# A change to a kernel

A Trainium2 kernel in Tile for eight cores. Each change is traced through the code before it is run; then its result is given, and at the end why.

## The inputs

From the reference program:

~~~python
D_MODEL = 1024
BATCH = 1
SEQ = 256
DEPTH = 2
N_META = 16
MIX_WIDTH = 512
N_BRANCH = 3
N_Q_HEADS = 8
N_KV_HEADS = 2
HEAD_DIM = 64
Q_GROUP = N_Q_HEADS // N_KV_HEADS
WINDOW = 128
BLOCK = 128
ROPE_THETA = 10000.0
SSM_GROUP_SIZE = 16
SSM_GROUPS = MIX_WIDTH // SSM_GROUP_SIZE
SSM_STATE = 64
DT_MIN = 1e-3
DT_MAX = 1e-1
POOL_WINDOWS = (2, 4, 8, 16)
POOL_GROUP = MIX_WIDTH // len(POOL_WINDOWS)
D_FF = 4 * D_MODEL
EPS = 1e-6
NEG_INF = -1e30
Q_W = N_Q_HEADS * HEAD_DIM
KV_W = N_KV_HEADS * HEAD_DIM
OFF_Q = 0
OFF_K = OFF_Q + Q_W
OFF_V = OFF_K + KV_W
OFF_SSM = OFF_V + KV_W
OFF_POOL = OFF_SSM + MIX_WIDTH
OFF_GATE = OFF_POOL + MIX_WIDTH
D_IN = OFF_GATE + N_BRANCH * D_MODEL
kernel_name = "hybrid_gated_swa_s5_pool_encoder"
~~~

The reference program's inputs, by name, type and shape, before any split over the cores:

~~~text
x: bfloat16 [1, 256, 1024]
meta_tokens: bfloat16 [16, 1024]
norm_mix: bfloat16 [2, 1024]
w_in: bfloat16 [2, 1024, 4864]
attn_sink: bfloat16 [2, 8]
ssm_lam_re: bfloat16 [2, 2, 32, 64]
ssm_lam_im: bfloat16 [2, 2, 32, 64]
ssm_log_dt: bfloat16 [2, 2, 32]
ssm_b_re: bfloat16 [2, 2, 32, 64, 16]
ssm_b_im: bfloat16 [2, 2, 32, 64, 16]
ssm_c_re: bfloat16 [2, 2, 32, 16, 64]
ssm_c_im: bfloat16 [2, 2, 32, 16, 64]
ssm_d: bfloat16 [2, 512]
ssm_glu_w: bfloat16 [2, 512, 512]
ssm_glu_b: bfloat16 [2, 512]
pool_w: bfloat16 [2, 4, 128, 128]
pool_scale: bfloat16 [2, 512]
w_branch: bfloat16 [2, 3, 512, 1024]
w_out: bfloat16 [2, 1024, 1024]
norm_mlp: bfloat16 [2, 1024]
w_up: bfloat16 [2, 1024, 4096]
w_down: bfloat16 [2, 4096, 1024]
norm_final: bfloat16 [1024]
~~~

## The kernel

This version passes the check below. Parts that the changes do not touch are left out, as marked.

~~~python
import numpy as np
import ml_dtypes
import concourse.bass as bass
from concourse import mybir
BF = mybir.dt.bfloat16
F32 = mybir.dt.float32
ALU = mybir.AluOpType
ACT = mybir.ActivationFunctionType
AX = mybir.AxisListType
D = 1024
L = 272
NTOK = 256
# ... lines 13 to 15 left out
CH = 34
T = 8
EPS = 1e-6
MAGIC = 12582912.0
def input_shard_spec():
    A = ("core_a", "core_b", "hbm")
    return {
# ... lines 23 to 37 left out
        "w_out": (None, None, A),
        "w_up": (None, None, A),
        "w_down": (None, None, A),
# ... lines 41 to 48 stand in the diff
    bwd = list(range(8, -1, -1)) + [0] + [1, 8]
    c0 = np.zeros((128, 64 + NP), np.float32)
# ... lines 51 to 54 left out
    ang = np.arange(L)[None, :] * inv[:, None]
    cos, sin = np.cos(ang), np.sin(ang)
    c64 = np.concatenate([cos, cos])
# ... lines 58 to 64 stand in the diff
        q = q0 + np.arange(128)
        ok = (np.abs(q[:, None] - k[None, :]) <= 128) | (k[None, :] < NM)
        mask[:, i, 1:] = np.where(ok, 0.0, -1e30)
    pb = np.zeros((8, 128, 3, L), np.float32)
    t = np.arange(L)
    s = np.arange(384)
    for r in range(8):
# ... lines 72 to 74 left out
        B = ((s[:, None] >= lo[None]) & (s[:, None] < hi[None])) / (hi - lo)[None].astype(np.float64)
        B = B - (s[:, None] == t[None])
        pb[r] = B.reshape(3, 128, L).transpose(1, 0, 2)
    return c0, rope.astype(bf), mask.astype(bf), pb.astype(bf)
def kernel(tc, ins, outs):
# ... lines 80 to 92 left out
    ):
        hg = [sb.tile([128, 8, L], BF, name="hg")] * 2
        sg = [sb.tile([8, 384], BF, name=f"sg{l}") for l in range(2)]
        yg = [[sb.tile([128, 4, L], BF, name=f"yg{c}") for c in range(3)]] * 2
# ... lines 97 to 103 left out
        A_ = nc.scalar
        c0 = sb.tile([128, 64 + NP], F32, name="c0")
        ident = c0[:, 0:64].bitcast(BF)
        idb = ident
        kvc = c0[:, 64:64 + 8 * NK].rearrange("p (a k) -> p a k", k=NK)
        stepc = c0[:, 64 + 8 * NK:]
        rope = sb.tile([128, 2, L], BF, name="rope")
        mask = sb.tile([128, 5, 273], BF, name="mask")
        pb = sb.tile([128, 3, L], BF, name="pb")
        xt = sb.tile([128, 2, 128], BF, name="xt")
# ... lines 114 to 116 left out
        ones = sb.tile([128, 128], BF, name="ones")
        Zs = sb.tile([64, 4, 240], BF, name="Zs")
# ... lines 119 to 141 stand in the diff
        for ci, nm in enumerate(("ssm_c_re", "ssm_c_im")):
            nc.gpsimd.dma_start(out=cnat[:, :, ci, :], in_=ins[nm].rearrange("l d g p n -> (d g p) l n"))
# ... lines 144 to 154 stand in the diff
        def load(dst, src):
            nc.sync.dma_start(out=dst, in_=src)
        def load_proj(l):
            w = W[l]
            wi = ins["w_in"][l].rearrange("(p j) n -> p j n", j=8)
            kv = (pid // 4) * 64
            load(w["U"][:], wi[:, :, bass.ds(pid * 64 + OFF_SSM, 64)])
            load(w["A"][:, :, 0:64], wi[:, :, bass.ds(pid * 64, 64)])
            load(w["A"][:, :, 64:128], wi[:, :, bass.ds(kv + OFF_K, 64)])
            if l == 0:
                load(rope[:], rope_d[:, :, :])
            load(w["VP"][:, :, 0:64], wi[:, :, bass.ds(kv + OFF_V, 64)])
            load(w["VP"][:, :, 64:128], wi[:, :, bass.ds(pid * 64 + OFF_POOL, 64)])
            if l == 0:
                load(dcol[:], ins["ssm_d"].rearrange("l (g p) -> p (l g)", p=16))
                load(skb[:], ins["attn_sink"].rearrange("l o -> o l").partition_broadcast(128).rearrange("p o l -> p (o l)"))
                load(mask[:, 0:3], mask_d[:, 0:3, :])
# ... lines 172 to 186 stand in the diff
            load(w["out"][:], ins["w_out"][l].rearrange("(p j) n -> p j n", j=8))
            if l == 0:
# ... lines 189 to 193 left out
        def load_dn(l, hf):
            gate(W[l]["dn"][0:1, 4 * hf, 0, 0:1])
# ... lines 196 to 201 stand in the diff
            v.memset(sg[l][:, L:], 1.0)
        X = sb.tile([128, 2, 4, CH + 1], BF, name="X")
# ... lines 204 to 206 left out
        def mm(out, lhsT, rhs, start, stop, skip=False):
            nc.tensor.matmul(out, lhsT, rhs, start=start, stop=stop, skip_group_check=skip)
        def warm(src, n):
            wp = pacc.tile([128, 512], F32, name="wp", tag="acc")
            for _ in range(n):
# ... lines 212 to 288 stand in the diff
            e.memset(d0[:, :, :, 0:1], 0.0)
            SSM[l]["d0"] = d0
# ... lines 291 to 311 stand in the diff
            def k1(t_):
                return t_[:, :, 10:11].rearrange("p a b -> p (a b)")
            nre = sb.tile([128, 8], F32, name="nre")
            fre = sb.tile([128, 8], F32, name="fre")
            fim = sb.tile([128, 8], F32, name="fim")
# ... lines 317 to 326 stand in the diff
            v.tensor_tensor(fim[:], fim[:], den[:], ALU.mult)
            bbb = [sb.tile([128, 8, 16], BF, name=f"bbb{c}") for c in range(2)]
# ... lines 329 to 336 left out
            v.tensor_tensor(bbb[1][:], tb[2][:], tb[3][:], ALU.add)
            R["bbb"] = bbb
# ... lines 339 to 350 stand in the diff
            id5 = ident.rearrange("k (d q g p) -> k g d q p", d=2, q=2, g=2)
            for g2 in range(2):
                for c in range(2):
                    mm(ctp[g2 * 64:(g2 + 1) * 64, c].rearrange("n (d q) p -> n d q p", d=2),
                       cnat[:, l, c, :], id5[:, g2], True, True)
            ct = sb.tile([128, 2, 4, 16], BF, name="ct", tag="ct")
            ctn = sb.tile([128, 4, 16], BF, name="ctn", tag="ctn")
            A_.copy(ct[:], ctp[:])
            A_.mul(ctn[:], ctp[:, 1], -1.0)
            SSM[l]["ct"] = (ct[:, 0], ct[:, 1], ctn[:])
# ... lines 361 to 366 left out
        def emit_G(l, c, e, nm):
            S = SSM[l]
            if "G" not in S:
                S["G"] = [sb.tile([128, 4, 10, 16], BF, name=f"G{i}", tag=f"G{i}") for i in range(2)]
            E, (c0_, c1_, cn) = S["E"], S["ct"]
            sh = [128, 4, 10, 16]
            if c == 0:
                combine(e, S["G"][0], E[0][:], E[1][:], c0_, c1_, ALU.subtract, 10, sh, nm)
            else:
                combine(e, S["G"][1], E[0][:], E[1][:], cn, c0_, ALU.subtract, 10, sh, nm)
        def emit_H(l):
            S = SSM[l]
            H = [sb.tile([128, 4, 8, 16], BF, name=f"H{i}", tag=f"H{i}") for i in range(2)]
            S["H"] = H
            sh = [128, 4, 8, 16]
# ... lines 382 to 385 left out
        def emit_m1(l):
            S = SSM[l]
            m1p = pt.tile([128, 4, 2, 128], BF, name="m1p", tag="pt")
            for c in range(2):
# ... lines 390 to 396 stand in the diff
                            dcol[:, l * 4:l * 4 + 4].unsqueeze(2).to_broadcast([16, 4, 16]), ALU.mult)
            SSM[l]["dd"] = dd
        def emit_taps(l):
            S = SSM[l]
            bbb, Gt, dd, c0_ = R["bbb"], S["G"], S["dd"], l * 4
            tap = sb.tile([16, 4, 240], BF, name="tap", tag="tap")
            tps = [ps.tile([16, 2, 240], F32, name=f"tp{gg}", tag="tb" if gg else "mm", **({"bufs": 1} if gg else {}))
                   for gg in range(2)]
            for q in range(2):
                for d in range(2):
                    for c in range(2):
                        for gg in range(2):
                            rows = slice(gg * 64, gg * 64 + 64)
                            cols = slice(112, 240) if d == 0 else slice(0, 128)
                            mm(tps[gg][:, q, cols], bbb[c][rows, c0_ + 2 * d + q, :],
                               Gt[c][rows, 2 * d + q, 1:9, :].rearrange("p a b -> p (a b)"),
                               start=(d == 0 and c == 0 and q == 0), stop=False, skip=True)
            for gg in range(2):
# ... lines 415 to 451 stand in the diff
                sem = cc.sems[si[0]]
                si[0] += 1
                inc = cc.remote_dma_broadcast_einops(dst, src, remote_sem=sem, repeat=pat,
                                                      sizes={"j": dst.shape[1]} if " j " in pat else None)
                cc.wait_inc(sem, inc, acquire=[dst])
            def send_h(hf, gain, dst, nm, n):
                hb = sb.tile([128, L], BF, name="hb" + nm, tag="hb")
# ... lines 459 to 470 left out
            alloc_weights(1)
            load_proj(0)
# ... lines 473 to 521 stand in the diff
                    mm(rp[:, 0:CH], ow[:, 112 - 16 * s:240 - 16 * s], sg[l][:, s:L:8], s == 0, s == 7)
                mm(rp[:, CH:CH + L], ones[0:8, :], sg[l][:, 0:L], True, True)
                for i in range(3):
                    mm(rp[:, CH + L + i:CH + L + i + 1], sg[l][:, i * 128:(i + 1) * 128], ones[0:8, 0:1], True, True)
                rl = sb.tile([128, NR], F32, name="rl", tag="rl")
# ... lines 527 to 564 stand in the diff
                        q = sgm % 2
                        for g2 in range(2):
                            rhs = U[:, q * 2 + g2, :]
# ... lines 568 to 576 stand in the diff
                v.tensor_tensor(T1[:], Sp[:], S["cos"], ALU.mult)
# ... lines 578 to 585 stand in the diff
                v.tensor_tensor_scan(fl(Z), fl(S["d0"]), fl(Wt), 0.0, ALU.mult, ALU.add)
                T3 = sb.tile(sh, BF, name="T3", tag="T1")
                T4 = sb.tile(sh, BF, name="T4", tag="T2")
# ... lines 589 to 596 stand in the diff
                        mm(Yp[g2][:, q], S["KT"][:, 2 * q + g2], U[:, 2 * q + g2, :], q == 0, False, skip=True)
                for q in range(2):
                    for d in range(2):
                        for c in range(2):
                            for g2 in range(2):
# ... lines 602 to 605 left out
                                mm(Yp[g2][:, q], S["G"][c][rows, sgm, k0:k0 + 8, :].rearrange("p a b -> p (a b)"), rhs,
                                   False, q == 1 and d == 1 and c == 1, skip=True)
                zc = sb.tile([128, 4, CH], BF, name="zc", tag="zc")
# ... lines 609 to 622 stand in the diff
                        mm(zp[:, t::8], Fs[:, t, 48 - 16 * g:112 - 16 * g], zc[:, g, :],
                           t == 0 and g == 0, t == 7 and g == 3, skip=True)
                zT = sb.tile([64, L], BF, name="zT", tag="zT")
# ... lines 626 to 655 stand in the diff
                    gp = ps.tile([128, L], F32, name="g_ps", tag="mm")
                    for j in range(8):
                        mm(gp[:, 0:n], w["Gt"][:, c, j, :], HG[:, j, t0:L], j == 0, j == 7)
                    gs = sb.tile([128, L], F32, name=f"gs{c}", tag=f"gm{c}")
                    v.tensor_tensor(gs[:, 0:n], gp[:, 0:n], rbc[:, t0:L], ALU.mult)
# ... lines 661 to 684 stand in the diff
                    mm(op[:, 0:n], vp[0:nk, kk, 0:64], pts[0:nk, kk, 0:n], kk == 0, kk == 2)
# ... lines 686 to 693 stand in the diff
                    gp = ps.tile([128, L], F32, name="gl_ps", tag="mm")
# ... lines 695 to 700 left out
                def branch(c, rhs, wt):
                    bp = ps.tile([128, L], F32, name="br_ps", tag="mm")
                    for j in range(4):
                        mm(bp[:, 0:n], wt[:, j, :], rhs[:, j, 0:n], j == 0, j == 3)
# ... lines 705 to 710 stand in the diff
                m0 = branch(0, yg[l][0], w["br"][:, 0])
# ... lines 712 to 725 left out
                hb = send_h(hm[:, 0:n], gcol[:, 2 + l:3 + l], hmg[l][:, :, 0:n], f"m{l}", n)
# ... lines 727 to 740 left out
                def up_chunk(jj):
# ... lines 742 to 746 left out
                    aa = sb.tile([128, L], BF, name=f"aa{jj}", tag=f"aa{jj}")
# ... lines 748 to 750 left out
                if l == 0:
                    emit_rang(1)
# ... lines 753 to 759 stand in the diff
                    r2 = sb.tile([128, L], F32, name="r2", tag="sinr")
                    A_.activation(r2l[:], r2p[:], ACT.Ln, scale=1.0 / D)
                    A_.activation(r2[:], r2l[:], ACT.Exp, scale=-1.0)
# ... lines 763 to 779 stand in the diff
                    v.tensor_tensor(h[:], dm[:], hm[:], ALU.add)
                    hb = send_h(h[:], gcol[:, 1:2], hg[1][:], "1", L)
                    send_ss(h[:], sg[1][:, 0:L], "1", L)
# ... lines 783 to 789 stand in the diff
                    r2p = ps.tile([128, 2], F32, name="r2p", tag="mm")
# ... lines 791 to 812 left out
                    v.tensor_reduce(sst[:], fin[:, :, 256:258].rearrange("p r t -> p t r"), axis=AX.X, op=ALU.add)
                    v.tensor_scalar(sst[:], sst[:], 1.0 / D, EPS, ALU.mult, ALU.add)
# ... lines 815 to 820 stand in the diff
~~~

## The check

Each version is built for the chip and then run in the instruction-level simulator with its race detector on. The run must end, and the outputs must be finite and agree with the reference within bounds. A version can fail by a data race, a semaphore race, a deadlock, NaN or inf, wrong values, a read of memory that it has not written, or a refusal by the build. The simulator fills memory that was never written with NaN and refuses most reads of bytes that still belong to an earlier tile. Tile gives a tile its slot at its first write; tiles of one tag take their slots in the order in which the code first writes them, while other ready work may be reordered; a deadlock over slots is found when the kernel is built.

## Change 1, to the kernel above

~~~diff
--- before.py
+++ after.py
@@ -41,8 +41,7 @@
     }
 NK = 12
 NP = 8 * NK + CH
-TW = 128
-M_ALL = 3 * 273
+TWO_PI = 6.28318
 def _constants():
     bf = ml_dtypes.bfloat16
     fwd = [0] + list(range(9)) + [1, 8]
@@ -58,7 +57,7 @@
     s64 = np.concatenate([-sin, sin])
     rope = np.zeros((128, 2, L), np.float32)
     rope[:, 0] = np.concatenate([c64 * 0.125, c64])
-    rope[:, 1] = np.concatenate([s64 * 0.125, s64])
+    rope[:, 1] = np.concatenate([-s64 * 0.125, -s64])
     mask = np.zeros((128, 5, 273), np.float32)
     k = np.arange(L)
     for i, q0 in enumerate((0, 128, 256, 16, 144)):
@@ -119,23 +118,24 @@
         Fs = sb.tile([128, 8, 112], BF, name="Fs")
         ow = sb.tile([8, 240], BF, name="ow")
         idf = sb.tile([128, 128], F32, name="idf")
-        lamr = sb.tile([128, 8], BF, name="lamr")
-        lami = sb.tile([128, 8], BF, name="lami")
-        ldt = sb.tile([128, 8], BF, name="ldt")
+        lam = sb.tile([16, 3, 64], BF, name="lam")
+        ldn = sb.tile([16, 1], BF, name="ldn")
+        lams = sb.tile([128, 2, 8], F32, name="lams")
+        lamr, lami = lams[:, 0], lams[:, 1]
+        perm = sb.tile([128, 128], BF, name="perm")
+        hpi = sb.tile([128, 1], F32, name="hpi")
         bre = sb.tile([128, 8, 16], BF, name="bre")
         bim = sb.tile([128, 8, 16], BF, name="bim")
         cnat = sb.tile([128, 2, 2, 64], BF, name="cnat")
         dcol = sb.tile([16, 8], BF, name="dcol")
         skb = sb.tile([128, 2], BF, name="skb")
-        A_.dma_start(out=xt[:], in_=ins["x"][0].rearrange("(i p) c -> p i c", p=128))
+        nc.sync.dma_start(out=xt[:], in_=ins["x"][0].rearrange("(i p) c -> p i c", p=128))
+        A_.dma_start(out=ldn[:], in_=ins["ssm_log_dt"].rearrange("l d g -> (l d g)").unsqueeze(1))
         nc.sync.dma_start(out=c0[:], in_=c0_d[:, :])
-        for g in range(2):
-            A_.dma_start(out=ldt[g * 64:(g + 1) * 64, :],
-                         in_=ins["ssm_log_dt"].rearrange("l d (q g) -> g (l d q)", q=2)[g:g + 1, :].partition_broadcast(64))
+        A_.dma_start(out=lam[:, 0, :], in_=ins["ssm_lam_re"].rearrange("l d g n -> (l d g) n"))
+        A_.dma_start(out=lam[:, 1, :], in_=ins["ssm_lam_im"].rearrange("l d g n -> (l d g) n"))
         nc.sync.dma_start(out=mt[:], in_=ins["meta_tokens"][:, :])
-        A_.dma_start(out=lami[:], in_=ins["ssm_lam_im"].rearrange("l d (q g) n -> (g n) (l d q)", q=2))
         nc.sync.dma_start(out=gcol[:, 0:2], in_=ins["norm_mix"].rearrange("l p -> p l"))
-        A_.dma_start(out=lamr[:], in_=ins["ssm_lam_re"].rearrange("l d (q g) n -> (g n) (l d q)", q=2))
         pid = nc.sync.partition_id()
         nc.gpsimd.dma_start(out=bre[:], in_=ins["ssm_b_re"].rearrange("l d (q g) n p -> (g n) (l d q) p", q=2))
         nc.gpsimd.dma_start(out=bim[:], in_=ins["ssm_b_im"].rearrange("l d (q g) n p -> (g n) (l d q) p", q=2))
@@ -144,11 +144,11 @@
         W = {}
         def alloc_weights(l):
             w = {}
-            for nm, shape in (("U", [128, 8, 64]), ("A", [128, 8, 128]), ("B", [128, 8, 128]), ("VP", [128, 8, 128]),
+            for nm, shape in (("U", [128, 8, 64]), ("A", [128, 8, 128]), ("VP", [128, 8, 128]),
                               ("Gt", [128, 3, 8, 128]), ("b2", [128, 4, 128]), ("pw", [128, 4, 128]), ("psc", [128, 4]),
                               ("br", [128, 2, 4, 128]), ("glu", [128, 4, 512]), ("gb", [128, 4]), ("out", [128, 8, 128]),
                               ("up", [128, 8, 512]), ("dn", [128, 8, 4, 128]), ("br2", [128, 4, 128])):
-                w[nm] = sb.tile(shape, BF, name=f"w{nm}{l}", tag=f"w{nm}" if nm in ("b2", "pw", "B", "br2") else f"w{nm}{l}")
+                w[nm] = sb.tile(shape, BF, name=f"w{nm}{l}", tag=f"w{nm}" if nm in ("b2", "pw", "br2") else f"w{nm}{l}")
             W[l] = w
         def gate(ap):
             v.memset(ap, 0.0)
@@ -172,15 +172,18 @@
                 load(pb[:], pb_d[bass.ds(pid, 1), :, :, :].rearrange("o p i t -> (o p) i t"))
             else:
                 load(mask[:, 3:5], mask_d[:, 3:5, :])
+        def load_pw(l):
+            w = W[l]
+            load(w["pw"][:], ins["pool_w"][l].rearrange("g p n -> p g n"))
+            load(w["b2"][:], ins["w_branch"][l, 2].rearrange("(g p) n -> p g n", p=128))
+            load(w["psc"][:], ins["pool_scale"][l].rearrange("(g p) -> p g", p=128))
         def load_mix(l):
             w = W[l]
             wi = ins["w_in"][l].rearrange("(p j) n -> p j n", j=8)
-            for c in (2, 0, 1):
+            for c in (2, 1, 0):
                 load(w["Gt"][:, c], wi[:, :, bass.ds(pid * 128 + (OFF_GATE + c * D), 128)])
-                if c == 2:
-                    load(w["pw"][:], ins["pool_w"][l].rearrange("g p n -> p g n"))
-                    load(w["b2"][:], ins["w_branch"][l, 2].rearrange("(g p) n -> p g n", p=128))
-                    load(w["psc"][:], ins["pool_scale"][l].rearrange("(g p) -> p g", p=128))
+                if c == 2 and l == 0:
+                    load_pw(l)
             load(w["gb"][:], ins["ssm_glu_b"][l].rearrange("(p j) -> p j", j=4))
             load(w["glu"][:], ins["ssm_glu_w"][l].rearrange("(p j) n -> p j n", j=4))
             load(w["br"][:], ins["w_branch"][l, 0:2].rearrange("c (p j) n -> p c j n", j=4))
@@ -196,6 +199,7 @@
             load(W[l]["dn"][:, 4 * hf:4 * hf + 4],
                  ins["w_down"][l].rearrange("(r p j) n -> p r j n", r=8, j=4)[:, 4 * hf:4 * hf + 4])
         v.memset(ones[:], 1.0)
+        v.memset(hpi[:], float(np.pi / 2))
         v.memset(ow[:], 0.0)
         v.memset(ow[:, 112:128], 1.0)
         for l in range(2):
@@ -212,77 +216,66 @@
                 mm(wp[:, 0:src.shape[-1]], ones[:], src, True, True, skip=True)
         def preload(name):
             A_.preload_act_table_set(name)
-        PI2_HI = float(np.float32(6.28125))
-        PI2_LO = float(np.float32(2 * np.pi - 6.28125))
-        def reduce_angle(x, shape, nm):
-            n = sb.tile(shape, F32, name=nm + "_n")
-            v.tensor_scalar(n[:], x[:], float(1 / (2 * np.pi)), MAGIC, ALU.mult, ALU.add)
-            v.tensor_scalar(n[:], n[:], MAGIC, None, ALU.subtract)
-            v.scalar_tensor_tensor(x[:], n[:], -PI2_HI, x[:], ALU.mult, ALU.add)
-            v.scalar_tensor_tensor(x[:], n[:], -PI2_LO, x[:], ALU.mult, ALU.add)
         R = {}
+        def fold_turns(e, x, shape, nm):
+            n = sb.tile(shape, F32, name=nm + "_n", tag=nm + "_n")
+            e.tensor_scalar(n[:], x[:], MAGIC, MAGIC, ALU.add, ALU.subtract)
+            e.tensor_tensor(x[:], x[:], n[:], ALU.subtract)
+        def emit_lam():
+            v.tensor_copy(lam[:, 2, :], ldn[:, 0:1].to_broadcast([16, 64]))
+            lamp = ps.tile([128, 3, 8], F32, name="lamp", tag="mm")
+            for ci in (2, 0, 1):
+                for g2 in range(2):
+                    mm(lamp[g2 * 64:(g2 + 1) * 64, ci, :], lam[:, ci, :], ident[0:16, g2:16:2], True, True, skip=True)
+            R["lamp"] = lamp
         def emit_dt():
+            lamp = R["lamp"]
             dt_ = sb.tile([128, 8], F32, name="dt_")
             a_ = sb.tile([128, 8], F32, name="a_")
             th = sb.tile([128, 8], F32, name="th")
-            A_.activation(dt_[:], ldt[:], ACT.Exp)
-            v.tensor_tensor(th[:], lami[:], dt_[:], ALU.mult)
-            v.tensor_tensor(a_[:], lamr[:], dt_[:], ALU.mult)
-            reduce_angle(v, th, [128, 8], "th")
-            R.update(th=th, a=a_)
-        def reduce_angle(eng, x, shape, nm):
-            n = sb.tile(shape, F32, name=nm + "_n", tag=nm + "_n")
-            eng.tensor_scalar(n[:], x[:], float(1 / (2 * np.pi)), MAGIC, ALU.mult, ALU.add)
-            eng.tensor_scalar(n[:], n[:], MAGIC, None, ALU.subtract)
-            eng.scalar_tensor_tensor(x[:], n[:], -PI2_HI, x[:], ALU.mult, ALU.add)
-            eng.scalar_tensor_tensor(x[:], n[:], -PI2_LO, x[:], ALU.mult, ALU.add)
+            A_.activation(dt_[:], lamp[:, 2], ACT.Exp)
+            v.tensor_tensor(a_[:], lamp[:, 0], dt_[:], ALU.mult)
+            v.scalar_tensor_tensor(th[:], lamp[:, 1], float(1 / (2 * np.pi)), dt_[:], ALU.mult, ALU.mult)
+            sh = [128, 8, NK]
+            ka = sb.tile(sh, F32, name="ka")
+            v.tensor_tensor(ka[:], a_[:].unsqueeze(2).to_broadcast(sh), kvc, ALU.mult)
+            fold_turns(v, th, [128, 8], "th")
+            mag = sb.tile(sh, F32, name="mag")
+            A_.activation(mag[:], ka[:], ACT.Exp)
+            R.update(th=th, mag=mag)
         def emit_angles():
             sh = [128, 8, NK]
-            ka = sb.tile(sh, F32, name="ka")
             ang = sb.tile(sh, F32, name="ang")
-            v.tensor_tensor(ka[:], R["a"][:].unsqueeze(2).to_broadcast(sh), kvc, ALU.mult)
-            mag = sb.tile(sh, F32, name="mag")
-            A_.activation(mag[:], ka[:], ACT.Exp)
-            preload("silu_and_others")
             v.tensor_tensor(ang[:], R["th"][:].unsqueeze(2).to_broadcast(sh), kvc, ALU.mult)
-            reduce_angle(v, ang, sh, "ang")
-            v.tensor_scalar(ang[:], ang[:], 3.14159, -3.14159, ALU.min, ALU.max)
+            fold_turns(v, ang, sh, "ang")
+            R["ang"] = ang
+        def sin_cos(x, sn, cs, ab):
+            A_.activation(ab, x, ACT.Abs)
+            A_.activation(sn, x, ACT.Sin, scale=TWO_PI)
+            A_.activation(cs, ab, ACT.Sin, scale=-TWO_PI, bias=hpi[:])
+        def emit_sins():
+            sh = [128, 8, NK]
+            ab = sb.tile(sh, F32, name="ab")
             sn = sb.tile(sh, F32, name="sn")
-            s2 = sb.tile(sh, F32, name="s2")
-            A_.activation(s2[:], ang[:], ACT.Sin, scale=0.5)
-            A_.activation(sn[:], ang[:], ACT.Sin)
-            R.update(mag=mag, sn=sn, s2=s2)
+            cs = sb.tile(sh, F32, name="cs")
+            sin_cos(R["ang"][:], sn[:], cs[:], ab[:])
+            R.update(sn=sn, cs=cs)
         def emit_rang(l):
             sh = [128, 4, CH]
             rang = sb.tile(sh, F32, name="rang", tag="rang")
             nc.gpsimd.tensor_tensor(rang[:], R["th"][:, l * 4:l * 4 + 4].unsqueeze(2).to_broadcast(sh),
                                     stepc.unsqueeze(1).to_broadcast(sh), ALU.mult)
-            n = sb.tile(sh, F32, name="rang_n", tag="rang_n")
-            g = nc.gpsimd
-            g.tensor_scalar(n[:], rang[:], float(1 / (2 * np.pi)), MAGIC, ALU.mult, ALU.add)
-            g.tensor_scalar(n[:], n[:], MAGIC, PI2_HI, ALU.subtract, ALU.mult)
-            g.tensor_tensor(rang[:], rang[:], n[:], ALU.subtract)
-            g.tensor_scalar(n[:], n[:], float(PI2_LO / PI2_HI), None, ALU.mult)
-            g.tensor_tensor(rang[:], rang[:], n[:], ALU.subtract)
-            g.tensor_scalar(rang[:], rang[:], 3.14159, -3.14159, ALU.min, ALU.max)
+            fold_turns(nc.gpsimd, rang, sh, "rang")
             R[f"rang{l}"] = rang
-        def emit_rot_sin(l):
-            rsn = sb.tile([128, 4, CH], F32, name="rsn", tag="rsn")
-            rs2 = sb.tile([128, 4, CH], F32, name="rs2", tag="rs2")
-            A_.activation(rsn[:], R[f"rang{l}"][:], ACT.Sin)
-            A_.activation(rs2[:], R[f"rang{l}"][:], ACT.Sin, scale=0.5)
-            R[f"rsn{l}"], R[f"rs2{l}"] = rsn, rs2
-        def emit_rot(l, e):
-            S = SSM[l]
-            rsn, rs2 = R[f"rsn{l}"], R[f"rs2{l}"]
+        def emit_rot(l):
+            rang = R[f"rang{l}"]
+            rab = sb.tile([128, 4, CH], F32, name="rab", tag="rab")
             rcs = sb.tile([128, 4, CH], BF, name="rcs", tag="rcs")
             rsin = sb.tile([128, 2, 4, CH], BF, name="rsin", tag="rsin")
-            e.tensor_tensor(rs2[:], rs2[:], rs2[:], ALU.mult)
-            e.tensor_scalar(rcs[:], rs2[:], -2.0, 1.0, ALU.mult, ALU.add)
-            e.tensor_scalar(rsin[:, 0], rsn[:], -1.0, None, ALU.mult)
-            e.tensor_copy(rsin[:, 1], rsn[:])
-            S["cos"] = rcs[:].unsqueeze(1).to_broadcast([128, 2, 4, CH])
-            S["sin"] = rsin
+            sin_cos(rang[:], rsin[:, 1], rcs[:], rab[:])
+            A_.activation(rsin[:, 0], rang[:], ACT.Sin, scale=-TWO_PI)
+            SSM[l]["cos"] = rcs[:].unsqueeze(1).to_broadcast([128, 2, 4, CH])
+            SSM[l]["sin"] = rsin
         def emit_d0(l, e):
             d0 = sb.tile([128, 2, 4, CH], F32, name="rd0", tag="rd0")
             e.tensor_copy(d0[:], R["mag"][:, l * 4:l * 4 + 4, 11:12].unsqueeze(1).to_broadcast([128, 2, 4, CH]))
@@ -291,21 +284,18 @@
         def emit_den():
             den = sb.tile([128, 8], F32, name="den")
             tmp8 = sb.tile([128, 8], F32, name="tmp8")
-            v.tensor_tensor(den[:], lamr[:], lamr[:], ALU.mult)
-            v.tensor_tensor(tmp8[:], lami[:], lami[:], ALU.mult)
+            v.tensor_copy(lams[:], R["lamp"][:, 0:2])
+            v.tensor_tensor(den[:], lamr, lamr, ALU.mult)
+            v.tensor_tensor(tmp8[:], lami, lami, ALU.mult)
             v.tensor_tensor(den[:], den[:], tmp8[:], ALU.add)
             v.reciprocal(den[:], den[:])
             R["den"] = den
         def emit_powers():
             sh = [128, 8, NK]
-            cs = sb.tile(sh, F32, name="cs")
             pr = sb.tile(sh, F32, name="pr")
             pi = sb.tile(sh, F32, name="pi")
-            s2, mag = R["s2"], R["mag"]
-            v.tensor_tensor(s2[:], s2[:], s2[:], ALU.mult)
-            v.tensor_tensor(pi[:], mag[:], R["sn"][:], ALU.mult)
-            v.tensor_scalar(cs[:], s2[:], -2.0, 1.0, ALU.mult, ALU.add)
-            v.tensor_tensor(pr[:], mag[:], cs[:], ALU.mult)
+            v.tensor_tensor(pi[:], R["mag"][:], R["sn"][:], ALU.mult)
+            v.tensor_tensor(pr[:], R["mag"][:], R["cs"][:], ALU.mult)
             R.update(pr=pr, pi=pi)
         def emit_bbar():
             pr, pi, den = R["pr"], R["pi"], R["den"]
@@ -317,10 +307,10 @@
             tmp8 = sb.tile([128, 8], F32, name="tmp8b")
             tmp9 = sb.tile([128, 8], F32, name="tmp9b")
             v.tensor_scalar(nre[:], k1(pr), -1.0, None, ALU.add)
-            v.tensor_tensor(tmp8[:], k1(pi), lami[:], ALU.mult)
-            v.tensor_tensor(fim[:], k1(pi), lamr[:], ALU.mult)
-            v.tensor_tensor(fre[:], nre[:], lamr[:], ALU.mult)
-            v.tensor_tensor(tmp9[:], nre[:], lami[:], ALU.mult)
+            v.tensor_tensor(tmp8[:], k1(pi), lami, ALU.mult)
+            v.tensor_tensor(fim[:], k1(pi), lamr, ALU.mult)
+            v.tensor_tensor(fre[:], nre[:], lamr, ALU.mult)
+            v.tensor_tensor(tmp9[:], nre[:], lami, ALU.mult)
             v.tensor_tensor(fre[:], fre[:], tmp8[:], ALU.add)
             v.tensor_tensor(fim[:], fim[:], tmp9[:], ALU.subtract)
             v.tensor_tensor(fre[:], fre[:], den[:], ALU.mult)
@@ -339,12 +329,8 @@
         SSM = [{}, {}]
         def emit_E(l):
             E = [sb.tile([128, 4, 10, 16], BF, name=f"E{c}", tag=f"E{c}") for c in range(2)]
-            for c, src in enumerate((R["pr"], R["pi"])):
-                sb_ = src[:, l * 4:l * 4 + 4, 0:10].unsqueeze(3).to_broadcast([128, 4, 10, 16])
-                if c == 0:
-                    A_.copy(E[c][:], sb_)
-                else:
-                    v.tensor_copy(E[c][:], sb_)
+            for c, src in ((1, R["pi"]), (0, R["pr"])):
+                A_.copy(E[c][:], src[:, l * 4:l * 4 + 4, 0:10].unsqueeze(3).to_broadcast([128, 4, 10, 16]))
             SSM[l]["E"] = E
         def emit_ct(l):
             ctp = ps.tile([128, 2, 4, 16], F32, name="ctp", tag="tb", bufs=1)
@@ -390,7 +376,8 @@
                 for sgm in range(4):
                     nc.tensor.transpose(m1p[:, sgm, c], S["H"][c][:, sgm].rearrange("p a b -> p (a b)"), idb)
             S["M1"] = sb.tile([128, 4, 2, 128], BF, name="M1", tag="M1")
-            A_.copy(S["M1"][:], m1p[:])
+            A_.copy(S["M1"][:, 0:2], m1p[:, 0:2])
+            v.tensor_copy(S["M1"][:, 2:4], m1p[:, 2:4])
         def emit_dd(l):
             dd = sb.tile([16, 4, 16], BF, name="dd", tag="dd")
             v.tensor_tensor(dd[:], ident[0:16, 0:16].unsqueeze(1).to_broadcast([16, 4, 16]),
@@ -415,37 +402,31 @@
                 for q in range(2):
                     mm(tps[gg][:, q, 112:128], dd[:, q * 2 + gg, :], ident[0:16, 0:16], start=False, stop=(q == 1), skip=True)
             A_.copy(tap[:, 0::2], tps[0][:])
-            v.tensor_copy(tap[:, 1::2], tps[1][:])
+            A_.copy(tap[:, 1::2], tps[1][:])
             S["tap"] = tap
         def emit_kt(l):
             S = SSM[l]
             ktp = ps.tile([128, 4, 128], F32, name="ktp", tag="tb", bufs=1)
-            for g in range(4):
-                for s in range(8):
-                    mm(ktp[:, g], Zs[0:16, 0, 112 - 16 * s:240 - 16 * s],
-                       S["tap"][:, g, (7 - s) * 16:(7 - s) * 16 + 128], start=(s == 0), stop=(s == 7))
+            for s in range(8):
+                mm(ktp[:], Zs[0:16, 0, 112 - 16 * s:240 - 16 * s],
+                   S["tap"][:, :, (7 - s) * 16:(7 - s) * 16 + 128], start=(s == 0), stop=(s == 7))
             S["KT"] = sb.tile([128, 4, 128], BF, name="KT", tag="KT")
             A_.copy(S["KT"][:], ktp[:])
-        def half_swap(l, e):
-            w = W[l]
-            e.tensor_copy(w["B"][:].rearrange("p j (a h d) -> p (j a) h d", a=2, h=2),
-                          w["A"][:].rearrange("p j (a h d) -> p (j a) h d", a=2, h=2)[:, :, ::-1, :])
         def pool_weights(l):
             w = W[l]
             pwp = pt.tile([128, 4, 128], BF, name="pwp", tag="pt")
             for g in range(4):
                 nc.tensor.transpose(pwp[:, g], w["pw"][:, g], idb)
             pwt = sb.tile([128, 4, 128], BF, name="pwt", tag="pwt")
-            A_.copy(pwt[:], pwp[:])
-            b2s = sb.tile([128, 4, 128], BF, name="b2s", tag="b2s")
-            nc.gpsimd.tensor_tensor(b2s[:], w["b2"][:], w["psc"][:].unsqueeze(2).to_broadcast([128, 4, 128]), ALU.mult)
+            pscf = sb.tile([128, 4], F32, name="pscf", tag="pscf")
+            A_.copy(pscf[:], w["psc"][:])
+            for g in range(4):
+                A_.activation(pwt[:, g], pwp[:, g], ACT.Copy, scale=pscf[:, g:g + 1])
             w2p = ps.tile([128, 4, 128], F32, name="w2p", tag="tb", bufs=1)
             for j in range(4):
                 for g in range(4):
-                    mm(w2p[g * 32:(g + 1) * 32, j], pwt[:, g, j::4], b2s[:, g], start=True, stop=True)
+                    mm(w2p[g * 32:(g + 1) * 32, j], pwt[:, g, j::4], w["b2"][:, g], start=True, stop=True)
             A_.copy(w["br2"][:], w2p[:])
-            w["gbh"] = sb.tile([128, 4], F32, name="wgbh", tag="wgbh")
-            v.tensor_scalar(w["gbh"][:], w["gb"][:], 0.5, None, ALU.mult)
         with tc.collective(replica_groups=G8, shared_outs=shared, sems=25) as cc:
             si = [0]
             def gather(dst, src, pat):
@@ -473,49 +454,50 @@
             load_mix(0)
             preload("natural_log_exp_and_others")
             warm(ones[:], 16)
+            emit_lam()
             hps = pt.tile([128, L], BF, name="hps", tag="pt")
             nc.tensor.transpose(hps[:, 0:16], mt[:], ident[0:16, 0:16])
             for i in range(2):
                 nc.tensor.transpose(hps[:, 16 + i * 128:144 + i * 128], xt[:, i, :], idb)
+            emit_dt()
+            preload("silu_and_others")
             hb = send_h(hps[:], gcol[:, 0:1], hg[0][:], "0", L)
-            emit_dt()
-            emit_ct(0)
-            warm(hb[:], 4)
             emit_angles()
             send_ss(hps[:], sg[0][:, 0:L], "0", L)
+            emit_rang(0)
+            emit_d0(0, nc.gpsimd)
+            emit_ct(0)
             h = sb.tile([128, L], F32, name="h_in", tag="hA")
-            A_.copy(h[:], hps[:])
-            emit_rang(0)
+            emit_sins()
             emit_den()
-            emit_d0(0, v)
             v.tensor_copy(Zs[:, :, 112:128], ident[0:64, 0:64].rearrange("k (g p) -> k g p", g=4))
             v.tensor_copy(Fs[:, :, 48:64], ident.rearrange("k (g p) -> k g p", g=8))
+            warm(hb[:], 9)
             emit_powers()
             emit_E(0)
-            emit_rot_sin(0)
-            preload("natural_log_exp_and_others")
+            emit_rot(0)
+            A_.copy(h[:], hps[:])
             emit_G(0, 0, nc.gpsimd, "P")
             emit_bbar()
             emit_H(0)
-            half_swap(0, v)
-            emit_G(0, 1, v, "H")
-            emit_rot(0, nc.gpsimd)
-            emit_dd(0)
+            nc.gpsimd.tensor_copy(perm[:].rearrange("k (a h d) -> k a h d", a=2, h=2),
+                                  ident.rearrange("k (a h d) -> k a h d", a=2, h=2)[:, :, ::-1, :])
             nc.gpsimd.tensor_copy(idf[:], ident)
-            for i in range(3):
-                nc.gpsimd.tensor_copy(mask[:, i, 0:1], skb[:, 0:1])
             for l in range(2):
                 w = W[l]
                 S = SSM[l]
                 HG = hg[l]
                 t0 = 0 if l == 0 else NM
                 n = L - t0
-                warm(hb[:, 0:L], 10)
+                if l == 1:
+                    warm(hb[:, 0:L], 10)
                 up_ = ps.tile([64, L], F32, name="u_ps", tag="mm")
                 for j in range(8):
                     mm(up_[:], w["U"][:, j, :], HG[:, j, :], j == 0, j == 7)
                 uT = sb.tile([64, L], BF, name="uT", tag="uT")
                 A_.copy(uT[:], up_[:])
+                if l == 0:
+                    preload("natural_log_exp_and_others")
                 NR = CH + L + 3
                 rp = ps.tile([128, NR], F32, name="rp", tag="mm")
                 for s in range(8):
@@ -527,38 +509,26 @@
                 rr_ = sb.tile([128, NR], F32, name="rr_", tag="rr_")
                 A_.activation(rl[:], rp[:], ACT.Ln, scale=1.0 / D)
                 A_.activation(rr_[:], rl[:], ACT.Exp, scale=-0.5)
-                preload("gelu_and_others")
                 rch = rr_[:, 0:CH].unsqueeze(1).to_broadcast([128, 4, CH])
                 rbc = rr_[:, CH:CH + L]
                 Up = ps.tile([128, 4, CH], F32, name="U_ps", tag="mm")
+                ap_ = ps.tile([128, L], F32, name="a_ps", tag="mm")
+                for j in range(4):
+                    mm(ap_[:], w["A"][:, j, :], HG[:, j, :], j == 0, False)
                 for g in range(4):
                     for s in range(8):
                         mm(Up[:, g], Zs[:, g, 112 - 16 * s:240 - 16 * s], uT[:, s::8], s == 0, s == 7)
                 U = sb.tile([128, 4, CH], BF, name="U", tag="U")
                 v.tensor_tensor(U[:], Up[:], rch, ALU.mult)
-                ap_ = ps.tile([128, L], F32, name="a_ps", tag="mm")
-                for j in range(8):
-                    mm(ap_[:], w["A"][:, j, :], HG[:, j, :], j == 0, j == 7)
-                cosr = sb.tile([128, L], F32, name="cosr", tag="cosr")
-                sinr = sb.tile([128, L], F32, name="sinr", tag="sinr")
-                nc.gpsimd.tensor_tensor(cosr[:], rope[:, 0], rbc, ALU.mult)
-                nc.gpsimd.tensor_tensor(sinr[:], rope[:, 1], rbc, ALU.mult)
-                def proj_b():
-                    bp_ = ps.tile([128, L], F32, name="b_ps", tag="mm")
-                    for j in range(8):
-                        mm(bp_[:], w["B"][:, j, :], HG[:, j, :], j == 0, j == 7)
-                    return bp_
-                def proj_v():
-                    vpp = ps.tile([128, 3, 128], F32, name="vpp", tag="mm")
-                    for i in range(3):
-                        m_ = 128 if i < 2 else 16
-                        for j in range(8):
-                            mm(vpp[0:m_, i, :], HG[:, j, i * 128:i * 128 + m_], w["VP"][:, j, :], j == 0, j == 7)
-                    return vpp
-                if l == 0:
-                    bp_ = proj_b()
-                    vpp = proj_v()
+                for j in range(4, 8):
+                    mm(ap_[:], w["A"][:, j, :], HG[:, j, :], False, j == 7)
+                if l == 0:
+                    emit_G(0, 1, v, "H")
+                    emit_dd(0)
                     emit_m1(0)
+                apb = sb.tile([128, L], BF, name="apb", tag="apb")
+                A_.copy(apb[:], ap_[:])
+                preload("gelu_and_others")
                 Sp = ps.tile([128, 2, 4, CH], F32, name="S_ps", tag="mm")
                 for c in range(2):
                     for sgm in range(4):
@@ -568,9 +538,32 @@
                             if sgm >= 2:
                                 rhs = rhs[:, ::-1]
                             mm(Sp[g2 * 64:g2 * 64 + 64, c, sgm], S["M1"][:, sgm, c, g2 * 64:g2 * 64 + 64], rhs, True, True)
-                if l == 1:
-                    bp_ = proj_b()
-                    vpp = proj_v()
+                if l == 0:
+                    emit_taps(0)
+                vpp = ps.tile([128, 3, 128], F32, name="vpp", tag="mm")
+                for i in range(3):
+                    m_ = 128 if i < 2 else 16
+                    for j in range(8):
+                        mm(vpp[0:m_, i, :], HG[:, j, i * 128:i * 128 + m_], w["VP"][:, j, :], j == 0, j == 7)
+                    if l == 0 and i == 0:
+                        emit_kt(0)
+                vp = sb.tile([128, 3, 128], BF, name="vp", tag="vp")
+                for i in range(3):
+                    m_ = 128 if i < 2 else 16
+                    A_.activation(vp[0:m_, i, :], vpp[0:m_, i, :], ACT.Copy, scale=rr_[0:m_, CH + L + i:CH + L + i + 1])
+                cosr = sb.tile([128, L], F32, name="cosr", tag="cosr")
+                sinr = sb.tile([128, L], F32, name="sinr", tag="sinr")
+                t1 = sb.tile([128, L], BF, name="t1", tag="t1")
+                t2 = sb.tile([128, L], BF, name="t2", tag="t2")
+                qT = sb.tile([64, L], BF, name="qT", tag="qT")
+                kT = sb.tile([64, L], BF, name="kT", tag="kT")
+                nc.gpsimd.tensor_tensor(cosr[:], rope[:, 0], rbc, ALU.mult)
+                nc.gpsimd.tensor_tensor(sinr[:], rope[:, 1], rbc, ALU.mult)
+                nc.gpsimd.tensor_tensor(t1[:], apb[:], cosr[:], ALU.mult)
+                nc.gpsimd.tensor_tensor(t2[:], apb[:], sinr[:], ALU.mult)
+                if l == 0:
+                    for i in range(3):
+                        nc.gpsimd.tensor_copy(mask[:, i, 0:1], skb[:, 0:1])
                 sh = [128, 2, 4, CH]
                 T1 = sb.tile(sh, BF, name="T1", tag="T1")
                 T2 = sb.tile(sh, BF, name="T2", tag="T2")
@@ -578,8 +571,6 @@
                 v.tensor_tensor(T2[:], Sp[:], S["sin"][:], ALU.mult)
                 Wt = sb.tile(sh, BF, name="Wt", tag="Wt")
                 v.tensor_tensor(Wt[:], T1[:], T2[:, ::-1], ALU.add)
-                if l == 0:
-                    emit_taps(0)
                 Z = sb.tile(sh, BF, name="Z", tag="Z")
                 def fl(t_):
                     return t_[:].rearrange("p a b c -> p (a b c)")
@@ -589,8 +580,21 @@
                 v.tensor_tensor(T3[:], Z[:], S["cos"], ALU.mult)
                 v.tensor_tensor(T4[:], Z[:], S["sin"][:], ALU.mult)
                 v.tensor_tensor(X[:, :, :, 1:CH + 1], T3[:], T4[:, ::-1], ALU.subtract)
-                if l == 0:
-                    emit_kt(0)
+                qk = ps.tile([128, L], F32, name="qk", tag="mm")
+                mm(qk[:], idb, t1[:], True, False)
+                mm(qk[:], perm[:], t2[:], False, True)
+                A_.copy(kT[:], qk[64:128, :])
+                A_.copy(qT[:], qk[0:64, :])
+                def pool_feats():
+                    pp = ps.tile([64, L], F32, name="pp", tag="mm")
+                    for i in range(3):
+                        m_ = 128 if i < 2 else 16
+                        mm(pp[:, 0:n], vp[0:m_, i, 64:128], pb[0:m_, i, t0:L], i == 0, i == 2)
+                    pf = sb.tile([64, L], BF, name="pf", tag="pf")
+                    A_.mul(pf[:, 0:n], pp[:, 0:n], 2.0)
+                    gather(yg[l][2][:, :, 0:n], pf[:, 0:n], "R (p j) f -> S (R p) j f")
+                if l == 1:
+                    pool_feats()
                 Yp = [ps.tile([128, 2, CH], F32, name=f"Y{g2}", tag="mm") for g2 in range(2)]
                 for g2 in range(2):
                     for q in range(2):
@@ -609,14 +613,18 @@
                 for g2 in range(2):
                     A_.activation(zc[:, g2::2], Yp[g2][:], ACT.Gelu)
                 preload("exp_and_others")
-                t1 = sb.tile([128, L], BF, name="t1", tag="t1")
-                t2 = sb.tile([128, L], BF, name="t2", tag="t2")
-                qT = sb.tile([64, L], BF, name="qT", tag="qT")
-                kT = sb.tile([64, L], BF, name="kT", tag="kT")
-                v.tensor_tensor(t1[:], ap_[:], cosr[:], ALU.mult)
-                v.tensor_tensor(t2[:], bp_[:], sinr[:], ALU.mult)
-                v.tensor_tensor(kT[:], t1[64:128, :], t2[64:128, :], ALU.add)
-                v.tensor_tensor(qT[:], t1[0:64, :], t2[0:64, :], ALU.add)
+                qt = [(0, 0, 128), (1, 128, 128), (2, 256, 16)] if l == 0 else [(3, 16, 128), (4, 144, 128)]
+                scs, Ps, sms, Pn, nms = [], [], [], [], []
+                for i, q0, m_ in qt:
+                    sc = ps.tile([128, 273], F32, name="sc", tag="mm")
+                    mm(sc[0:m_, :], ident[0:m_, 0:m_], mask[0:m_, i, :], True, False, skip=True)
+                    mm(sc[0:m_, 1:273], qT[:, q0:q0 + m_], kT[:], False, True, skip=True)
+                    scs.append(sc)
+                for k_, (i, q0, m_) in enumerate(qt):
+                    nmx = sb.tile([128, 1], F32, name=f"nmx{k_}", tag=f"nmx{k_}")
+                    junk = sb.tile([128, 273], BF, name=f"junk{k_}", tag="junk")
+                    v.tensor_scalar(junk[0:m_, :], scs[k_][0:m_, :], -1.0, None, ALU.mult, ALU.min, accum_out=nmx[0:m_, :])
+                    nms.append(nmx)
                 zp = ps.tile([64, L], F32, name="z_ps", tag="mm")
                 for t in range(8):
                     for g in range(4):
@@ -626,30 +634,15 @@
                 v.tensor_copy(zT[:], zp[:])
                 gather(yg[l][1][:], zT[:], "R (p j) f -> S (R p) j f")
                 load_up(l)
-                vp = sb.tile([128, 3, 128], BF, name="vp", tag="vp")
-                for i in range(3):
-                    m_ = 128 if i < 2 else 16
-                    A_.activation(vp[0:m_, i, :], vpp[0:m_, i, :], ACT.Copy, scale=rr_[0:m_, CH + L + i:CH + L + i + 1])
-                qt = [(0, 0, 128), (1, 128, 128), (2, 256, 16)] if l == 0 else [(3, 16, 128), (4, 144, 128)]
-                scs, Ps, sms, Pn = [], [], [], []
-                for i, q0, m_ in qt:
-                    sc = ps.tile([128, 273], F32, name="sc", tag="mm")
-                    mm(sc[0:m_, :], ident[0:m_, 0:m_], mask[0:m_, i, :], True, False, skip=True)
-                    mm(sc[0:m_, 1:273], qT[:, q0:q0 + m_], kT[:], False, True, skip=True)
-                    scs.append(sc)
+                if l == 0:
+                    pool_feats()
                 for k_, (i, q0, m_) in enumerate(qt):
-                    nmx = sb.tile([128, 1], F32, name=f"nmx{k_}", tag=f"nmx{k_}")
-                    junk = sb.tile([128, 273], BF, name=f"junk{k_}", tag="junk")
-                    v.tensor_scalar(junk[0:m_, :], scs[k_][0:m_, :], -1.0, None, ALU.mult, ALU.min, accum_out=nmx[0:m_, :])
                     P = sb.tile([128, 273], BF, name=f"P{k_}", tag=f"P{k_}")
                     sm = sb.tile([128, 1], F32, name=f"sm{k_}", tag=f"sm{k_}")
-                    A_.activation(P[0:m_, :], scs[k_][0:m_, :], ACT.Exp, bias=nmx[0:m_, :], accum_out=sm[0:m_, :])
-                    Ps.append(P)
-                    sms.append(sm)
-                for k_, (i, q0, m_) in enumerate(qt):
-                    v.reciprocal(sms[k_][0:m_, :], sms[k_][0:m_, :])
+                    A_.activation(P[0:m_, :], scs[k_][0:m_, :], ACT.Exp, bias=nms[k_][0:m_, :], accum_out=sm[0:m_, :])
+                    v.reciprocal(sm[0:m_, :], sm[0:m_, :])
                     pn = sb.tile([128, L], BF, name=f"Pn{k_}", tag=f"Pn{k_}")
-                    v.tensor_scalar(pn[0:m_, :], Ps[k_][0:m_, 1:273], sms[k_][0:m_, :], None, ALU.mult)
+                    v.tensor_scalar(pn[0:m_, :], P[0:m_, 1:273], sm[0:m_, :], None, ALU.mult)
                     Pn.append(pn)
                 tg = {}
                 def gate_c(c):
@@ -661,24 +654,17 @@
                     tg[c] = sb.tile([128, L], BF, name=f"tg{c}", tag=f"tg{c}")
                     A_.activation(tg[c][:, 0:n], gs[:, 0:n], ACT.Tanh, scale=0.5)
                 gate_c(2)
-                pp = ps.tile([64, L], F32, name="pp", tag="mm")
-                for i in range(3):
-                    m_ = 128 if i < 2 else 16
-                    mm(pp[:, 0:n], vp[0:m_, i, 64:128], pb[0:m_, i, t0:L], i == 0, i == 2)
-                pf = sb.tile([64, L], BF, name="pf", tag="pf")
-                A_.mul(pf[:, 0:n], pp[:, 0:n], 2.0)
-                gather(yg[l][2][:, :, 0:n], pf[:, 0:n], "R (p j) f -> S (R p) j f")
-                gate_c(0)
                 ptp = pt.tile([128, 3, L], BF, name="ptp", tag="pt")
                 pts = sb.tile([128, 3, L], BF, name="pts", tag="pts")
-                for kk in range(3):
-                    nk = 128 if kk < 2 else 16
-                    for k_, (i, q0, m_) in enumerate(qt):
+                for k_, (i, q0, m_) in enumerate(qt):
+                    for kk in range(3):
+                        nk = 128 if kk < 2 else 16
                         nc.tensor.transpose(ptp[0:nk, kk, q0 - t0:q0 - t0 + m_], Pn[k_][0:m_, kk * 128:kk * 128 + nk],
                                             ident[0:m_, 0:m_])
                 v.tensor_copy(pts[:, 0, 0:n], ptp[:, 0, 0:n])
                 A_.copy(pts[:, 1, 0:n], ptp[:, 1, 0:n])
                 v.tensor_copy(pts[0:16, 2, 0:n], ptp[0:16, 2, 0:n])
+                gate_c(1)
                 op = ps.tile([64, L], F32, name="o_ps", tag="mm")
                 for kk in range(3):
                     nk = 128 if kk < 2 else 16
@@ -686,8 +672,10 @@
                 oT = sb.tile([64, L], BF, name="oT", tag="oT")
                 v.tensor_scalar(oT[:, 0:n], op[:, 0:n], 2.0, None, ALU.mult)
                 gather(yg[l][0][:, :, 0:n], oT[:, 0:n], "R (p j) f -> S (R p) j f")
-                pool_weights(l)
-                gate_c(1)
+                if l == 0:
+                    pool_weights(0)
+                w["gbh"] = sb.tile([128, 4], F32, name="wgbh", tag="wgbh")
+                v.tensor_scalar(w["gbh"][:], w["gb"][:], 0.5, None, ALU.mult)
                 yz = yg[l][1]
                 ys = sb.tile([128, 4, L], BF, name="ys", tag="ys")
                 for jj in range(4):
@@ -705,6 +693,7 @@
                     m = sb.tile([128, L], F32, name=f"m{c}", tag=f"gm{c}")
                     v.scalar_tensor_tensor(m[:, 0:n], tg[c][:, 0:n], 1.0, bp[:, 0:n], ALU.add, ALU.mult)
                     return m
+                gate_c(0)
                 m2 = branch(2, yg[l][2], w["br2"])
                 m1 = branch(1, ys, w["br"][:, 1])
                 v.tensor_tensor(m2[:, 0:n], m1[:, 0:n], m2[:, 0:n], ALU.add)
@@ -753,7 +742,6 @@
                 for jj in range(4):
                     aa = up_chunk(jj)
                 if l == 0:
-                    load_proj(1) if False else None
                     r2p = ps.tile([128, L], F32, name="r2p", tag="mm")
                     mm(r2p[:], ones[0:8, :], smg[l][:], True, True)
                     r2l = sb.tile([128, L], F32, name="r2l", tag="cosr")
@@ -763,17 +751,18 @@
                     preload("silu_and_others")
                     gate(W[1]["U"][0:1, 0, 0:1])
                     load_proj(1)
+                    load_pw(1)
                     emit_taps(1)
-                    emit_rot_sin(1)
+                    emit_rot(1)
                     preload("natural_log_exp_and_others")
                     emit_d0(1, v)
-                    emit_rot(1, v)
                     dp = pacc.tile([128, L], F32, name="dn_ps", tag="acc")
                     for jj in range(4):
                         for r in range(8):
                             mm(dp[:], w["dn"][:, r, jj, :], ag[l][jj][:, r, :], jj == 0 and r == 0, jj == 3 and r == 7)
                         if jj == 0:
                             emit_kt(1)
+                            pool_weights(1)
                     dm = sb.tile([128, L], F32, name="dm", tag="rl")
                     v.tensor_tensor(dm[:], dp[:], r2[:], ALU.mult)
                     h = sb.tile([128, L], F32, name="h1", tag="hA")
@@ -783,7 +772,6 @@
                     gate(W[1]["Gt"][0:1, 2, 0, 0:1])
                     load_mix(1)
                     nc.sync.dma_start(out=gfb[:], in_=ins["norm_final"][:].unsqueeze(0).partition_broadcast(128))
-                    half_swap(1, v)
                     for i in range(2):
                         nc.gpsimd.tensor_copy(mask[:, 3 + i, 0:1], skb[:, 1:2])
                 else:
@@ -815,6 +803,6 @@
                     A_.activation(sst[:], sst[:], ACT.Ln)
                     A_.activation(sst[:], sst[:], ACT.Exp, scale=-0.5)
                     for i in range(2):
-                        ot = sb.tile([128, 8, 128], BF, name=f"ot{i}", tag=f"aa{i}" if False else f"ot{i}")
+                        ot = sb.tile([128, 8, 128], BF, name=f"ot{i}", tag=f"ot{i}")
                         v.tensor_scalar(ot[:], fin[:, :, i * 128:(i + 1) * 128], sst[:, i:i + 1], None, ALU.mult)
                         nc.sync.dma_start(out=outs[0][0, i * 128:(i + 1) * 128, :].rearrange("t (r c) -> t r c", r=8), in_=ot[:])
~~~

### Trace

1. Hunks, in order.
- Constants: `TWO_PI = 6.28318`; `rope[:, 1]` negated.
- New SBUF tiles `lam`, `ldn`, `lams`, `perm`, `hpi`, with new DMAs; `xt` moves to the sync queue.
- Weight `B` dropped; `load_pw` split out (shared tags `wpw`, `wb2`); gate load order 2, 1, 0; memset of `hpi`.
- Angles kept in turns (`fold_turns`); `emit_lam` writes `lamp` (PSUM, tag `mm`); `sin_cos`; `emit_rot` on ScalarE; `emit_den` fills `lams`.
- `emit_E` and `tap` copies on ScalarE; `M1` copy split over two engines; `emit_kt` uses 8 matmuls of 512 columns (tag `tb`); pool scale moved onto `pwt`.
- Preamble reordered; `ap_` group split around `Up`; `apb`, `qk` (tag `mm`); taps, `vp`, scores and `pool_feats` moved; gates 2, 1, 0; `gbh` moved; `pool_weights(1)` hoisted into layer 0.

2. Does `lamp` reproduce the old layout? The old column was `(l d q)`, the old partition `(g n)`. The row of `lam` is l·8+d·4+q·2+g, 16 rows. With `ident[0:16, g2:16:2]` as moving operand, out[n, j] = lam[2j+g2, n]. For j=0, g2=1 the row is 1 (q=0, g=1). For j=3, g2=0 it is 6 (d=1, q=1). For j=7, g2=1 it is 15. The mapping equals the old one. Each of the six matmuls is a whole group, and the Trainium skill (PSUM — Partial Sum Buffer) says the start flag clears bits, not data, so earlier columns survive. All six read partitions 0 to 15, one row tile. `lam[:, 2]` is written by the `tensor_copy` from `ldn`, planes 0 and 1 by DMA.

3. Readers of `lamp`. ScalarE reads `lamp[:, 2]`, VectorE reads planes 0 and 1, all in one 96-byte tile. Tile serialises two engines on one bank of a tile. Each VectorE instruction has one PSUM input. `lams` is written by `v.tensor_copy(lams[:], R["lamp"][:, 0:2])` in `emit_den`, ahead of its squares and of `emit_bbar`. That copy is the last reader and frees the slot before the layer loop needs it.

4. Is the trigonometry in range? MAGIC = 1.5·2^23, so (x+MAGIC)−MAGIC in fp32 is the nearest integer and x ends in [−0.5, 0.5]. The Sin argument is at most 0.5·6.28318 = 3.14159, the old clamp value. The cosine is sin(π/2 − 2π|x|), argument within ±π/2. `fwd` and `bwd` are integers, so folding `th` first is harmless. The fill of `stepc` is left out; the old `th` was also reduced by whole turns before that product. `rsin[:, 0]` is −sin and `rsin[:, 1]` is +sin as before. `hpi` is set at the top. GpSimd's fold touches SBUF only.

5. Activation tables. Both Exp calls of `emit_dt` precede `preload("silu_and_others")`. `emit_sins` and `emit_rot(0)` follow it. The Ln/Exp set returns through `if l == 0: preload(...)` before `rl`, and for layer 1 through the preload after `emit_rot(1)`. The Trainium skill (ScalarE: Activation LUTs) lists abs and copy as present in every set, which covers `Abs` and the interleaved copies.

6. Rotary sign. `perm[k, (a,h,d)] = ident[k, (a,1−h,d)]`, so the second matmul adds t2[swap(m)] = a[swap(m)]·sinr[swap(m)] to row m. For m=0: swap is 32, the new table holds −(+sin), the old term was a[32]·(−sin). For m=32: swap is 0, the new table holds +sin, the old term was a[0]·(+sin). Rows 64 to 127 behave alike. The signs agree. `qk` is 272 fp32 columns, start on the first matmul only. GpSimd reads `apb`, the SBUF copy, never `ap_`. The extra bf16 rounding of `apb` is of the size already taken by `t1`. `kT` is copied from partitions 64 to 127 into 0 to 63, each operand with its own start partition on a quadrant boundary.

7. Split groups. `ap_` starts at j=0, pauses at j=3, and resumes with `False` at j=4 to 7. `Up` is another live tile, hence another bank, and its starts leave the bits of `ap_` alone. `ktp` likewise sits between `vpp` groups i=0 and i=1 in its own bank. `ktp[:]` is 4·128·4 = 2048 bytes, exactly one bank. s=0 reads tap columns 112:240, s=7 reads 0:128, both inside 240. The single start at s=0 covers all 512 columns.

8. `M1`: `m1p` is 4·2·128·2 = 2048 bytes, read by ScalarE and VectorE. It is one tile, so the pair is serialised; halves 0:2 and 2:4 cover `M1`.

9. Producers before consumers in layer 0. `emit_taps(0)` needs `bbb`, both `G` and `dd`; `emit_G(0, 1, ...)` and `emit_dd(0)` now come just before `emit_m1(0)`. `emit_kt(0)` follows the taps and precedes `Yp`. The sink column `mask[:, i, 0:1]` is copied before the `sc` matmuls. `tg[1]` and `tg[0]` exist before their branches. `gbh` is written per layer from `gb`, which `load_mix` loads.

10. Pool weights. `pwp[:, g]` has the output channel of `pool_w` on partitions, the contraction index shared with `b2`. Scaling `pwt` by `pscf[:, g]` there equals the old scaling of `b2`. `load_pw(1)` needs the `wpw` and `wb2` slots, last read in `pool_weights(0)` earlier in layer 0. `br2` of layer 1 waits for `branch(2)` of layer 0, also earlier. Both releases precede the requests.

11. Can slots deadlock? The pool depths are left out. Tag `tb` runs `ctp`, `tp1`, `ktp`, `w2p`, each freed by a ScalarE copy that needs no later tile. Tag `mm` in layer 0's first-write order, from `up_` to `pp`: `up_`, `rp`, `ap_`, `Up`, `Sp`, `tp0`, `vpp`, `qk`, `Yp0`, `Yp1`, three `sc`, `zp`, `pp`. `Sp` is freed by `T1`, `T2`; `vpp` by the `vp` copies; each `sc` by its Exp. None depends on a later slot, apart from the pairs `ap_`/`Up` and `Yp0`/`Yp1`, and the three `sc` of layer 0, whose Exps are written on ScalarE behind `A_.mul(pf[:, 0:n], pp[:, 0:n], 2.0)` and so behind `pp`. `hps` (tag `pt`) is freed by `A_.copy(h[:], hps[:])` before `m1p`.

12. Gathers. Their number is unchanged and each takes its own `cc.sems[si[0]]`, so reordering shares no semaphore. In layer 1 the remote write into `yg[1][2]`, the same tile as `yg[0][2]`, comes earlier. It depends on `vp`, hence on `hg[1]` gathered from all eight cores, and each core's `h1` derives from its layer-0 branch reads of that tile. The chain orders the overwrite.

13. Space: `B` (2 KiB) and `b2s` (1 KiB) go; `apb`, `perm` and `lam` add about 1.2 KiB. SBUF use falls.

14. Weighing. No fault followed from the printed lines. The riskiest new access is the early `gather(yg[l][2]...)` in layer 1, closed by its dependence on `HG` through `vpp`. Remaining doubt lies in the unseen pool depths and in the builder's view of the strided 512-column operand and the `ldn` DMA. The version is expected to pass.

Verdict before the run: it passes the check (chance of passing: 76 in 100).

### Result

The version passed the check.

## Why change 1 passed

A near version read memory that it had not written, or went out of bounds:

~~~text
concourse.bass_interp.WorkerFailure: Worker process crashed during simulation: 1 (exit code 1), 2 (exit code 1), 4 (exit code 1), 5 (exit code 1), 6 (exit code 1), 8 (exit code 1)
Worker 1 raised RuntimeError: Attempt to read data for sbuf tensor wgb1_195 (id: 68) accessed memory that's uninitialized
(The other workers' errors are in this exception's `raised`, and on stderr.)
~~~

From that version to this one:

~~~diff
--- before.py
+++ after.py
@@ -428,6 +428,4 @@
                     mm(w2p[g * 32:(g + 1) * 32, j], pwt[:, g, j::4], w["b2"][:, g], start=True, stop=True)
             A_.copy(w["br2"][:], w2p[:])
-            w["gbh"] = sb.tile([128, 4], F32, name="wgbh", tag="wgbh")
-            v.tensor_scalar(w["gbh"][:], w["gb"][:], 0.5, None, ALU.mult)
         with tc.collective(replica_groups=G8, shared_outs=shared, sems=25) as cc:
             si = [0]
@@ -677,4 +675,6 @@
                 if l == 0:
                     pool_weights(0)
+                w["gbh"] = sb.tile([128, 4], F32, name="wgbh", tag="wgbh")
+                v.tensor_scalar(w["gbh"][:], w["gb"][:], 0.5, None, ALU.mult)
                 yz = yg[l][1]
                 ys = sb.tile([128, 4, L], BF, name="ys", tag="ys")
~~~

The exposed place was the hoist of `pool_weights(1)` into layer 0's down-projection (`if jj == 0: emit_kt(1); pool_weights(1)`). That call is traced after `load_proj(1)` and `load_pw(1)` but before `load_mix(1)`. The rule, from the code: every tile a hoisted helper reads and does not first write itself needs a writer traced ahead of the call, since dependencies follow trace order.

In this version the helper reads `w["pw"]`, `w["b2"]` and `w["psc"]`, all three loaded by `load_pw(1)`. The near version's fourth input, `w["gb"]`, is loaded only by `load(w["gb"][:], ins["ssm_glu_b"][l]...)` inside `load_mix`.

The near version still ended `pool_weights` with `v.tensor_scalar(w["gbh"][:], w["gb"][:], 0.5, None, ALU.mult)`. With l=1 that read came before `load_mix(1)`, on a tile with its own tag and no writer yet. The message names exactly that tile: `wgb1_195` is `f"w{nm}{l}"` with nm = gb, l = 1, "uninitialized". Layer 0 was safe because `load_mix(0)` stands in the preamble. The kernel before the change held the same line in the helper, protected by calling `pool_weights(l)` inside layer l, after `load_mix(l)`.

Moving the two `gbh` lines into the layer body, just before `yz = yg[l][1]`, restores that order for both layers. On a chip (not run), the near version would likely have scaled stale SBUF bytes into layer 1's `gbh`.

The trace in hindsight. Step 9 held the deciding fact ("`gbh` is written per layer from `gb`, which `load_mix` loads") and step 10 checked the other inputs of the hoisted helper. Neither said that `load_mix(1)` follows `pool_weights(1)`, and step 14 ranked the early gather as riskiest instead.

Step 13 counts correctly: "`apb`, `perm` and `lam` add about 1.2 KiB" is right (544+256+384 = 1184 bytes), and so is "`B` (2 KiB) and `b2s` (1 KiB) go" (2048 and 1024 bytes per partition); the conclusion stands. 

Steps 4 (`stepc`), 11 (pool depths) and 12 (the link from `h1` to the branch reads) rested on left-out lines. The pass settles, for the build and simulator, the pool depths, the strided 512-column operand and the `ldn` DMA.

To carry over. When a per-layer helper is called earlier, list every tile it reads and does not first write itself, and find, for that layer index, a writer traced before the new call site; where the input is loaded later, either its load moves ahead of the call, as in `load_pw(1)`, or the lines that read it leave the helper.
